# A change to a kernel

A Trainium2 kernel in raw Bass. Each change is traced through the code before it is run; then its result is given, and at the end why.

## The inputs

From the reference program:

~~~python
D_MODEL = 1024
BATCH = 1
SEQ = 1024
DEPTH = 1
DEC_BATCH = 8
DEC_SEQ = 4
PAST_LEN = 1024
PAGE_SIZE = 128
HEAD_DIM = 64
MIX_W = D_MODEL
ATT_W = MIX_W // 2
SB_HEADS = ATT_W // HEAD_DIM
SB_BIAS_INIT = -7.0
CONV_CH = MIX_W - ATT_W
CONV_WIDTH = 31
IN_W = 3 * ATT_W + 2 * CONV_CH
Q_BLOCK = 128
N_EXPERTS = 16
N_EXPERT_GROUPS = 4
EXPERTS_PER_GROUP = N_EXPERTS // N_EXPERT_GROUPS
TOP_K = 2
D_EXPERT = D_MODEL // 2
EPS = 1e-6
kernel_name = 'hymba_stickbreak_conformer_moe_step'
_drawn_inputs = setup_inputs
def setup_inputs(seed: int = 0) -> dict:
    key = jax.random.key(seed)
    ks = jax.random.split(key, 32)
    f32 = jnp.float32
    n_pages = PAST_LEN // PAGE_SIZE
    n_used = DEC_BATCH * n_pages
    n_pool = n_used + n_used // 4
    nrm = lambda k, shape, s: jax.random.normal(k, shape, f32) * s
    page_table = jax.random.permutation(ks[5], n_pool)[:n_used].reshape(DEC_BATCH, n_pages).astype(jnp.int32)
    return {
        'x_prompt': nrm(ks[0], (BATCH, SEQ, D_MODEL), 1.0),
        'x_sample': nrm(ks[1], (DEC_BATCH, DEC_SEQ, D_MODEL), 1.0),
        'cache_k': nrm(ks[2], (DEPTH, n_pool, PAGE_SIZE, SB_HEADS, HEAD_DIM), 1.0),
        'cache_v': nrm(ks[3], (DEPTH, n_pool, PAGE_SIZE, SB_HEADS, HEAD_DIM), 1.0),
        'state_conv': nrm(ks[4], (DEPTH, DEC_BATCH, CONV_WIDTH - 1, CONV_CH), 0.5),
        'page_table': page_table,
        'c_prompt': nrm(ks[6], (BATCH, D_MODEL), 1.0),
        'c_sample': nrm(ks[7], (DEC_BATCH, D_MODEL), 1.0),
        'w_ada': nrm(ks[8], (DEPTH, D_MODEL, 6 * D_MODEL), 0.5 * D_MODEL ** -0.5),
        'b_ada': nrm(ks[9], (DEPTH, 6 * D_MODEL), 0.02),
        'norm_mix': 1.0 + nrm(ks[10], (DEPTH, D_MODEL), 0.05),
        'norm_ffn': 1.0 + nrm(ks[11], (DEPTH, D_MODEL), 0.05),
        'w_in': nrm(ks[12], (DEPTH, D_MODEL, IN_W), D_MODEL ** -0.5),
        'q_norm': 1.0 + nrm(ks[13], (DEPTH, HEAD_DIM), 0.05),
        'k_norm': 1.0 + nrm(ks[14], (DEPTH, HEAD_DIM), 0.05),
        'sb_bias': SB_BIAS_INIT + nrm(ks[25], (DEPTH, SB_HEADS), 0.1),
        'conv_w': nrm(ks[15], (DEPTH, CONV_WIDTH, CONV_CH), CONV_WIDTH ** -0.5),
        'conv_b': nrm(ks[16], (DEPTH, CONV_CH), 0.02),
        'conv_ln_g': 1.0 + nrm(ks[17], (DEPTH, CONV_CH), 0.05),
        'conv_ln_b': nrm(ks[18], (DEPTH, CONV_CH), 0.02),
        'w_out': nrm(ks[19], (DEPTH, MIX_W, D_MODEL), MIX_W ** -0.5),
        'w_router': nrm(ks[20], (D_MODEL, N_EXPERTS), D_MODEL ** -0.5),
        'b_router': nrm(ks[21], (N_EXPERTS,), 0.01),
        'w_gate': nrm(ks[22], (DEPTH, N_EXPERTS, D_MODEL, D_EXPERT), D_MODEL ** -0.5),
        'w_up': nrm(ks[23], (DEPTH, N_EXPERTS, D_MODEL, D_EXPERT), D_MODEL ** -0.5),
        'w_down': nrm(ks[24], (DEPTH, N_EXPERTS, D_EXPERT, D_MODEL), D_EXPERT ** -0.5),
    }
def setup_inputs(seed=0):
    import zlib
    import numpy as np
    out = dict(_drawn_inputs(seed))
    spreads = {}
    factors = {'cache_k': 7.533,
     'cache_v': 5.912,
     'q_norm': 8.0,
     'sb_bias': 6.979,
     'conv_b': 5.156,
     'conv_ln_g': 4.128,
     'conv_ln_b': 8.0}
    for name, (base, spread) in spreads.items():
        noise = np.random.default_rng([zlib.crc32(name.encode()), seed]).standard_normal(out[name].shape)
        drawn = base * np.exp(spread * noise) if base else spread * noise
        out[name] = jnp.asarray(drawn.astype(out[name].dtype))
    for name, factor in factors.items():
        out[name] = (out[name] * factor).astype(out[name].dtype)
    return out
~~~

## The kernel

This version passes the check below. Parts that the changes do not touch are left out, as marked.

~~~python
from contextlib import ExitStack
import concourse.bass as bass
from concourse import mybir
F32 = mybir.dt.float32
BF16 = mybir.dt.bfloat16
I32 = mybir.dt.int32
ALU = mybir.AluOpType
ACT = mybir.ActivationFunctionType
AX_X = mybir.AxisListType.X
P = 128
EPS = 1e-6
NEG = -1.0e30
# ... lines 13 to 18 left out
    def wait(self, back=0):
# ... lines 20 to 25 left out
def decoder_step(nc, x_prompt, x_sample, cache_k, cache_v, state_conv, page_table, c_prompt, c_sample,
# ... lines 27 to 30 left out
    SEQ, D = x_prompt.shape[1:]
# ... lines 32 to 39 left out
    E, _, F = w_gate.shape[1:]
# ... lines 41 to 43 left out
    NTP = SEQ // P
    NT = NTP + 1
    TOK = SEQ + NS
    NPAIR = H // 2
# ... lines 48 to 50 left out
    UR = P // 2
# ... lines 52 to 63 left out
    qT_d = nc.dram_tensor("qT_d", [NPAIR, P, SEQ], F32).ap()
    kT_d = nc.dram_tensor("kT_d", [NPAIR, P, SEQ], F32).ap()
# ... lines 66 to 79 left out
    with ctx:
# ... lines 81 to 93 left out
        before = sb("before", [P, P], BF16)
# ... lines 95 to 151 left out
        bank = ctx.enter_context(nc.psum_tensor("bank", [P, 8, 512], F32))
# ... lines 153 to 176 left out
        GX = TAIL + SEQ
# ... lines 178 to 193 left out
        WIDE = (SEQ, SEQ // 2)
# ... lines 195 to 202 left out
        oT = big[:, O0:].rearrange("p (c n) -> p c n", c=NPAIR)
# ... lines 204 to 330 left out
        names = ("c_in const_in pool_const c_sig c_silu cT_ps cT_sb st_ps st_sb ada_used rows_done late_used "
# ... lines 332 to 334 left out
                 "qk_mm keep_done sig_done scan_done a_done at_ps at_sb pv_mm o_sb w_attn_in w_conv_in "
# ... lines 336 to 340 left out
        S = {n: sem(n) for n in names}
# ... lines 342 to 411 left out
        def stage_pair(eng, pair):
            s = pair % 2
            eng.dma_start(stage[:, s, 0, :], qT_d[pair]).then_inc(stage_in[s], 16)
            eng.dma_start(stage[:, s, 1, :], kT_d[pair]).then_inc(stage_in[s], 16)
            eng.dma_start(stage[:, s, 2, :].rearrange("p (b n) -> p b n", b=NTP),
                          vp_out[:, pair * P:(pair + 1) * P].rearrange("(b p) n -> p b n", p=P))\
                .then_inc(stage_in[s], 16)
        block = ctx.enter_context(nc.Block())
        QB_ORDER = [qb for i in range(NTP // 2) for qb in (NTP - 1 - i, i)]
        U = NPAIR * NTP
        CYCLES = U // 2
        assert NTP == 8 and NPG == 8 and DB == 8 and CYCLES == 2 * DB and KS == 2 * PAGE
        def unit(u):
            return u // NTP, QB_ORDER[u % NTP]
        def keys(u):
            return (QB_ORDER[u % NTP] + 1) * P
        SUB = [(u, b0, min(b0 + 4, QB_ORDER[u % NTP] + 1)) for u in range(U)
               for b0 in range(QB_ORDER[u % NTP] // 4 * 4, -1, -4)]
        assert all([SUB[3 * c + i][0] for i in range(3)] == [2 * c, 2 * c, 2 * c + 1] for c in range(CYCLES))
        def subs_before(u):
            return sum(k < u for k, _, _ in SUB)
        PAGES = {c: (list(range(8)) if c == 0 else list(range(4 * (c + 1), 4 * (c + 2))) if c + 1 < CYCLES else [])
                 for c in range(CYCLES)}
        ROUND = []
        for c in range(CYCLES):
# ... lines 437 to 442 left out
            if c == CYCLES - 2:
                ROUND += [("m", 0)]
        ROUND += [("a", 2 * (3 * CYCLES - 1) + h) for h in range(2)]
        TURN_BANK = {item: 4 + i % 2 for i, item in enumerate(ROUND)}
        @block.sync
        def _(sp):
# ... lines 449 to 534 left out
            def stage_first():
                n = SEQ - P
# ... lines 537 to 621 left out
            def store_h2(t):
# ... lines 623 to 625 left out
                else:
                    sp.dma_start(h2_d[SEQ:TOK, :].rearrange("b (j n) -> j b n", j=4), h2[t % 2][:, 0:AC])\
# ... lines 628 to 656 left out
            for t in range(NT):
                if t == NBT + 2:
                    sp.wait_ge(S["pv_mm"], U)
# ... lines 660 to 740 left out
        def _(pool):
# ... lines 742 to 810 left out
            y_smp = cvT[:, :, SEQ:TOK].rearrange("p c (b n) -> p c b n", b=DB)
# ... lines 812 to 839 left out
            pool.wait_ge(S["pv_mm"], U)
# ... lines 841 to 863 left out
            for s in range(NEB):
                pool.indirect_dma_start(out=xb[:, s, :], out_offset=None, in_=yp, in_offset=rows_at(eo_col[:, s:s + 1]),
                                        bounds_check=SEQ - 1, **FAR).then_inc(xb_in[s], EARLY)
# ... lines 867 to 876 left out
            def gather_out(t, s, cols, before=None):
# ... lines 878 to 886 left out
                pool.indirect_dma_start(out=xb[:, s, :], out_offset=None, in_=yp, in_offset=rows_at(o_col[:, s, 0:1]),
                                        bounds_check=SEQ - 1, **FAR).then_inc(xb_in[s], 16)
# ... lines 889 to 893 left out
            def scatter_prompt(s):
                pool.indirect_dma_start(out=yp, out_offset=rows_at(o_col[:, s, 0:1]), in_=xb[:, s, :], in_offset=None,
                                        bounds_check=SEQ - 1, **FAR).then_inc(out_st[s], 16)
# ... lines 897 to 901 left out
            for s in range(NEB):
                pool.wait_ge(S["e_done"], N0["e_done"] + s + 1)
                pool.indirect_dma_start(out=yp, out_offset=rows_at(eo_col[:, s:s + 1]), in_=ye[:, s, :], in_offset=None,
                                        bounds_check=SEQ - 1, **FAR).then_inc(out_st[s], EARLY)
# ... lines 906 to 940 left out
        def _(act):
# ... lines 942 to 945 left out
            nc.scalar.activation(cT[:, :, 0:1 + DB],
                                 bank[:, 0, 0:KD * 16].rearrange("p (k n) -> p k n", k=KD)[:, :, 0:1 + DB],
                                 ACT.Copy).then_inc(S["cT_sb"], 1)
            act.wait_ge(S["grow_ps"], N0["grow_ps"] + 1)
            nc.scalar.activation(grow, bank[:, 1, 0:AC], ACT.Copy).then_inc(S["grow_sb"], 1)
# ... lines 951 to 957 left out
            def norm_x(t):
                act.wait_ge(S["x_rstd"], t + 1)
                act.wait_ge(S["x_sq"], t + 1)
                nc.scalar.activation(hrow[:, t % 2, :], xt[:, t % 2, :], ACT.Copy,
# ... lines 962 to 975 left out
            def evac_taps():
                act.wait_ge(S["st_ps"], 1)
                nc.scalar.activation(cw[:, :, 0:CW + 3],
                                     bank[:, 7, 0:NCH * 64].rearrange("p (k n) -> p k n", k=NCH)[:, :, 0:CW + 3],
                                     ACT.Copy).then_inc(S["st_sb"], 1)
                nc.scalar.activation(nbb[:, :], bb[:, :], ACT.Copy, scale=-1.0)
                nc.scalar.activation(nbs[:, :], bs[:, :], ACT.Copy, scale=-1.0)
            def evac_state(j):
                act.wait_ge(S["st_ps"], j + 2)
                for ch in range(NCH):
                    nc.scalar.activation(
                        glu_s[:, ch, 4 * j:4 * j + 4, 0:TAIL],
                        bank[:, 7, ch * 120:(ch + 1) * 120].rearrange("p (b n) -> p b n", b=4),
                        ACT.Copy).then_inc(S["st_sb"], 1)
            def evac_post(t):
                if t < NTP:
                    act.wait_ge(S["post_ps"], 3 * t + 1)
                    nc.scalar.activation(glu_x[:, :, TAIL + t * P:TAIL + (t + 1) * P],
                                         bank[:, 7, :].rearrange("p (k n) -> p k n", k=NCH), ACT.Copy)\
                        .then_inc(S["glu_sb"], 1)
                    for j, (dst, done) in enumerate(((qT_t, "q_sb"), (kT_t, "k_sb"))):
# ... lines 997 to 999 left out
                        nc.scalar.activation(dst, bank[:, 5 + j, :], ACT.Copy).then_inc(S[done], 1)
                    if t == NTP - 1:
                        for w, own in ((0, qT_t), (1, kT_t), (2, v_t[:, t % 2, :])):
                            if w < 2:
                                act.wait_ge(S[("q_sb", "k_sb")[w]], NTP)
                            nc.scalar.activation(stage[:, 0, w, SEQ - P:SEQ], own[:, 0:P], ACT.Copy)\
                                .then_inc(S["own_staged"], 1)
                else:
                    act.wait_ge(S["post_ps"], 3 * t + 3)
                    nc.scalar.activation(glu_s[:, :, :, TAIL:],
                                         bank[:, 7, 0:P].rearrange("p (c b n) -> p c b n", c=NCH, b=DB),
                                         ACT.Copy).then_inc(S["glu_sb"], 1)
                    for j, (dst, done) in enumerate(((qTs, "q_sb"), (kTs, "k_sb"))):
                        nc.scalar.activation(dst[:, :, :],
                                             bank[:, 5 + j, 0:P].rearrange("p (k n) -> p k n", k=NPAIR),
                                             ACT.Copy).then_inc(S[done], 1)
# ... lines 1016 to 1022 left out
            for t in range(NTP):
# ... lines 1024 to 1035 left out
                    square_x(t + 2)
                act.wait_ge(S["mm_chunk"], NCHUNK * t + 4)
                if t >= 1:
                    act.wait_ge(S["qk_scaled"], t)
                nc.scalar.activation(sq_t, flat[:, 0:1024], ACT.Square).then_inc(S["qk_sq"], 1)
                if t == 1:
                    evac_state(0)
                act.wait_ge(S["mm_chunk"], NCHUNK * t + 5)
                if t >= 2:
                    act.wait_ge(kv_st[s], 32 * (t // 2))
                nc.scalar.activation(v_t[:, s, :], bank[:, 4 if t >= 1 else 2, :], ACT.Copy).then_inc(S["v_done"], 1)
                if t == 1:
                    evac_state(1)
                if t + 2 < NT:
                    norm_x(t + 2)
            s = NTP % 2
            act.wait_ge(S["mm_chunk"], MM_ALL)
            act.wait_ge(S["glu_done"], NTP - 1)
            nc.scalar.activation(sg_t[:, s, 0:P], bank[:, 3, P:2 * P], ACT.Sigmoid).then_inc(S["sg_done"], 1)
            act.wait_ge(S["qk_scaled"], NTP)
            nc.scalar.activation(sq_t[:, 0:2 * P], bank[:, 0, 0:2 * P], ACT.Square).then_inc(S["qk_sq"], 1)
            nc.scalar.activation(smp_v, bank[:, 0, 2 * P:3 * P], ACT.Copy).then_inc(S["v_done"], 1)
            evac_post(NTP - 1)
            evac_post(NT - 1)
            def sigmoids(i):
                keeps(i)
                sigs(i)
            def keeps(i):
                u, b0, b1 = SUB[i]
                K, w = keys(u), u % 2
                pair, _ = unit(u)
                first = WIDE[w] - K + b0 * P
                n = (b1 - b0) * P
                for h in range(2):
                    act.wait_ge(S["qk_mm"], 2 * i + h + 1)
                    if u >= 2:
                        moved = i % 3 == 0 and u % NTP == 0
                        act.wait_ge(S["a_done"], 2 * (i - 2 if moved else i - 3) + h + 1)
                    nc.scalar.activation(keep[w][h][:, first:first + n], bank[:, 2 * (i % 2) + h, 0:n],
                                         ACT.Sigmoid, scale=-(HD ** -0.5),
                                         bias=nbb[:, 2 * pair + h:2 * pair + h + 1]).then_inc(S["keep_done"], 1)
            def sigs(i):
                u, b0, b1 = SUB[i]
                w = u % 2
                pair, _ = unit(u)
                n = (b1 - b0) * P
                for h in range(2):
                    if u >= 2:
                        act.wait_ge(S["at_ps"], 2 * (i - 3) + h + 1)
                    nc.scalar.activation(sig[w][h][:, b0 * P:b1 * P], bank[:, 2 * (i % 2) + h, 0:n], ACT.Sigmoid,
                                         scale=HD ** -0.5, bias=bb[:, 2 * pair + h:2 * pair + h + 1])\
                        .then_inc(S["sig_done"], 1)
            def evac_aT(i):
                u, b0, b1 = SUB[i]
                if u >= 2:
                    act.wait_ge(S["pv_mm"], u - 1)
                for h in range(2):
                    act.wait_ge(S["at_ps"], 2 * i + h + 1)
                    nc.scalar.activation(aT[u % 2][h][:, b0 * P:b1 * P], bank[:, TURN_BANK["a", 2 * i + h], 0:(b1 - b0) * P],
                                         ACT.Copy).then_inc(S["at_sb"], 1)
            def evac_page(n):
                if n == 0:
                    act.wait_ge(kv_st[0], 32 * (NTP // 2))
                    act.wait_ge(kv_st[1], 32 * (NTP // 2) + 16)
                act.wait_ge(S["kt_ps"], 8 + n + 1)
                act.wait_ge(S["s_mm"], n // NPG)
                g = n % NPG
                nc.scalar.activation(kT[:, :, g * P:(g + 1) * P],
                                     bank[:, TURN_BANK["k", n], :].rearrange("p (c n) -> p c n", c=NPAIR),
                                     ACT.Copy).then_inc(S["kt_act"], 1)
            def sigmoids_s(b):
                act.wait_ge(S["s_mm"], b + 1)
                act.wait_ge(S["s_at"], b)
                act.wait_ge(S["s_a"], b)
                for dst, scale, bias, done in ((keep_s, -(HD ** -0.5), nbs, "s_keep"), (sig_s, HD ** -0.5, bs, "s_sig")):
                    nc.scalar.activation(dst[:, 0:KS], bank[:, 7, 0:KS], ACT.Sigmoid, scale=scale, bias=bias[:, :])\
                        .then_inc(S[done], 1)
                    nc.scalar.activation(dst[3 * NS:, KS:KS + DS], bank[3 * NS:, 7, KS:KS + DS], ACT.Sigmoid,
                                         scale=scale, bias=bias[3 * NS:, :]).then_inc(S[done], 1)
            def evac_o_all(b):
# ... lines 1116 to 1125 stand in the diff
                if j >= 1:
                    act.wait_ge(S["ln_sum2"], N0["ln_sum2"] + j)
                nc.scalar.activation(ln_a[:, :, 0:n], cvT[:, :, c0:c0 + n], ACT.Square).then_inc(S["ln_sq"], 1)
            sigmoids(0)
            for c in range(CYCLES):
                if c in (1, 5, 9):
                    if c == 1:
                        act.wait_ge(S["qkT_st"], 32 * NTP)
                        act.wait_ge(kv_st[1], 32 * (NTP // 2) + 16)
                    else:
                        act.wait_ge(S["pv_mm"], 2 * c - 2)
                    stage_pair(act, (c + 3) // 4)
                keeps(3 * c + 1)
                if c >= 1:
# ... lines 1140 to 1146 stand in the diff
                sigs(3 * c + 2)
                evac_aT(3 * c)
                for n in PAGES[c][2:]:
                    evac_page(n)
# ... lines 1151 to 1158 stand in the diff
                    ln_square(0)
                if c % 2 == 0:
                    sigmoids_s(c // 2)
# ... lines 1162 to 1169 stand in the diff
                if j >= 1:
                    act.wait_ge(S["ln_done"], N0["ln_done"] + j)
                for ch in range(NCH):
                    nc.scalar.activation(ln_b[:, ch, 0:n], cvT[:, ch, c0:c0 + n], ACT.Sigmoid,
                                         scale=cw[:, ch, CW + 1:CW + 2], bias=cw[:, ch, CW + 2:CW + 3])\
                        .then_inc(S["ln_sig"], 1)
            def square(t):
                act.wait_ge(S["x1_done"], N0["x1_done"] + t + 1)
                if 1 <= t < NTP:
                    act.wait_ge(S["x2_var"], N0["x2_var"] + t)
                n, at, squares = (D, 4, sqx) if t < NTP else (AC, 5, ln_s[0])
                nc.scalar.activation(squares[:, 0:n], x1[:, t % 3, 0:n], ACT.Square, accum_out=st[:, at:at + 1])\
                    .then_inc(S["x2_sq"], 1)
            def strip_logits(t):
                n = P if t < NTP else NS
                act.wait_ge(S["lgT_ps"], N0["lgT_ps"] + t + 1)
                if t >= 2:
                    act.wait_ge(S["lg_mm"], t - 1)
                nc.scalar.activation(lgT[:, t % 2, 0:n], lg_strip[:, t % 2, 0:n], ACT.Copy).then_inc(S["lgT_sb"], 1)
            def evac_xe(s):
                act.wait_ge(S["e_xps"], N0["e_xps"] + s + 1)
                for j in range(2):
                    nc.scalar.activation(xeT[:, s, 4 * j:4 * j + 4, :],
                                         bank[:, XE_BANKS[s][j], :].rearrange("p (k n) -> p k n", k=4), ACT.Copy)\
                        .then_inc(S["e_xsb"], 1)
            def early_sigmoid(s):
                act.wait_ge(S["e_gu"], N0["e_gu"] + s + 1)
                nc.scalar.activation(acte[:, s, :], bank[:, EG_BANK[s], :], ACT.Sigmoid).then_inc(S["e_sig"], 1)
            def evac_acte(s):
                act.wait_ge(S["e_aps"], N0["e_aps"] + s + 1)
                nc.scalar.activation(acteT[:, s, :, :], bank[:, EA_BANK[s], :].rearrange("p (k n) -> p k n", k=KF), ACT.Copy)\
                    .then_inc(S["e_asb"], 1)
            ln_gate(0)
            for t in range(NT):
                if t < NTP - 1:
                    square(t)
                if t == NBT:
                    act.wait_ge(S["e_z"], N0["e_z"] + 1)
                    nc.scalar.activation(b_e, b_z, ACT.Exp).then_inc(S["e_exp"], 1)
                if t == NTP - 2:
                    square(NTP - 1)
                    evac_xe(0)
                act.wait_ge(S["h2_ps"], N0["h2_ps"] + t + 1)
                if t < NTP:
                    for j in range(2):
                        nc.scalar.activation(h2T[:, t % 2, 4 * j:4 * j + 4, :],
                                             bank[:, 4 + j, :].rearrange("p (k n) -> p k n", k=4), ACT.Copy)\
                            .then_inc(S["h2T_sb"], 1)
                else:
                    nc.scalar.activation(h2T[:, t % 2, 0:2, :], bank[:, 4, 0:2 * P].rearrange("p (k n) -> p k n", k=2),
                                         ACT.Copy).then_inc(S["h2T_sb"], 2)
                for j, at in LN_AT.items():
                    if t == at:
                        ln_square(j)
                    if t == at + 1:
                        ln_gate(j)
                if t == LN_AT[2] + 1:
                    nc.scalar.activation(st[:, 60:61], mhalf[:, 0:1], ACT.Exp)
                if t == NBT + 1:
                    act.wait_ge(S["e_hot"], N0["e_hot"] + 1)
                    nc.scalar.activation(b_at32, b_at, ACT.Copy).then_inc(S["e_hot32"], 1)
                if t == NTP - 2:
                    square(NTP)
                    evac_xe(1)
                if t < NTP - 1:
                    strip_logits(t)
            strip_logits(NT - 2)
            strip_logits(NT - 1)
            act.wait_ge(S["z_ready"], N0["z_ready"] + 1)
            nc.scalar.activation(r_e, r_z, ACT.Exp).then_inc(S["exp_ready"], 1)
            for s in range(NEB):
                early_sigmoid(s)
            evac_acte(0)
            act.wait_ge(S["hot_ready"], N0["hot_ready"] + 1)
            nc.scalar.activation(at_row32, at_row, ACT.Copy).then_inc(S["row32_ready"], 1)
            act.wait_ge(S["eq_ready"], 1)
            nc.scalar.activation(tile_id[:, :, 0, :], tile_id[:, :, 2, :], ACT.Copy, scale=part[:, 0:1])\
                .then_inc(S["part_ready"], 1)
            evac_acte(1)
            def turned_lo(s):
                nc.scalar.activation(xgT[:, s, 0:4, :],
                                     bank[:, 4, :].rearrange("p (k n) -> p k n", k=4), ACT.Copy)\
# ... lines 1252 to 1260 left out
            def turned_act(t, d):
                act.wait_ge(S["aT_ps"], t + 1)
                act.wait_ge(S["y_mm"], 2 * t + 2)
                nc.scalar.activation(actT[:, d, :, :], bank[:, 4, :].rearrange("p (k n) -> p k n", k=KF), ACT.Copy)\
# ... lines 1265 to 1277 left out
            for hf in range(2):
                act.wait_ge(S["aT_ps"], last + 1 + hf)
                nc.scalar.activation(actT[:, 1, 2 * hf:2 * hf + 2, :],
                                     bank[:, 4 + hf, 2 * P * hf:2 * P * (hf + 1)].rearrange("p (k n) -> p k n", k=2), ACT.Copy)\
                    .then_inc(S["aT_sb"], 1)
        @block.tensor
        def _(pe):
# ... lines 1285 to 1418 left out
                        mm.then_inc(S["mm_chunk"], 1)
                if k == KD - 2:
                    turn_h(1)
            for t in range(1, NTP):
                s = t % 2
                pe.wait_ge(S["hT_sb"], 2 * t + 2)
                for n, (cc, freed) in enumerate(zip(CHUNKS, ("glu_done", "glu_done", "qk_scaled", "qk_scaled",
                                                             "v_done"))):
                    pe.wait_ge(S[freed], t)
                    if cc < 2:
                        pe.wait_ge(S["qk_sq"], t)
                    if cc == 4:
                        pe.wait_ge(S["sg_done"], t)
                        pe.wait_ge(S["v_done"], t)
                    if cc == 2:
                        pe.wait_ge(S["sg_done"], t + 1)
                    for k in range(KD):
                        mm = pe.matmul(bank[:, 4 if cc == 2 else cc, :], hT[:, s, k, :], w_in_sb[:, k, cc * 512:(cc + 1) * 512],
                                       start=(k == 0), stop=(k == KD - 1))
                    mm.then_inc(S["mm_chunk"], 1)
                    if t == 1 and n == 0:
                        turn_taps()
                    if n == 1:
                        turn_post(t - 1)
                    if n == 2:
                        turn_h(t + 1)
                    if t == 1 and n >= 3:
                        turn_state(n - 3)
                    for m in late_chunks(t, n):
                        ada_late(m)
            sample_chunks()
            turn_post(NTP - 1)
            turn_post(NTP)
            pe.wait_ge(S["qk_var"], NT)
            pe.wait_ge(S["late_rows"], NADA - 2)
            pe.wait_ge(S["mm_chunk"], MM_ALL)
            pe.sem_inc(S["kt_ps"], 8)
            pe.sem_inc(S["s_pv"], 1)
            def scores(i):
                u, b0, b1 = SUB[i]
                pair, qb = unit(u)
                s, n = pair % 2, (b1 - b0) * P
                if u % NTP == 0 and b1 > qb:
                    pe.wait_ge(stage_in[s], 48 * (pair // 2 + 1))
                if u == 0:
                    pe.wait_ge(S["own_staged"], N0["own_staged"] + 3)
                if i >= 2:
                    pe.wait_ge(S["sig_done"], 2 * (i - 1))
                own = b1 > qb
                for h in range(2):
                    mm = pe.matmul(bank[:, 2 * (i % 2) + h, 0:n], stage[64 * h:64 * h + 64, s, 0, qb * P:(qb + 1) * P],
                                   stage[64 * h:64 * h + 64, s, 1, b0 * P:b1 * P], start=True, stop=not own)
                    if not own:
                        mm.then_inc(S["qk_mm"], 1)
                if own:
                    for h in range(2):
                        pe.matmul(bank[:, 2 * (i % 2) + h, n - P:n], identb[:, :], causal[:, :],
                                  start=False, stop=True).then_inc(S["qk_mm"], 1)
            def turn_bank_free(item):
                at = ROUND.index(item)
                if at >= 2:
                    kind, n = ROUND[at - 2]
                    if kind == "a":
                        pe.wait_ge(S["at_sb"], n + 1)
                    elif kind == "k":
                        pe.wait_ge(S["kt_act"], n + 1)
                    else:
                        pe.wait_ge(S["ln_cent"], N0["ln_cent"] + 1)
                else:
                    pe.wait_ge(S["q_sb"], NT)
            def turn_a(i):
                u, b0, b1 = SUB[i]
                for h in range(2):
                    pe.wait_ge(S["a_done"], 2 * i + h + 1)
                    turn_bank_free(("a", 2 * i + h))
                    for kb in range(b0, b1):
                        mm = pe.transpose(bank[:, TURN_BANK["a", 2 * i + h], (kb - b0) * P:(kb - b0 + 1) * P],
                                          sig[u % 2][h][:, kb * P:(kb + 1) * P], identf[:, :])
                    mm.then_inc(S["at_ps"], 1)
            def values(u):
# ... lines 1499 to 1509 stand in the diff
            def turn_page(n):
                b, g = n // NPG, n % NPG
                pe.wait_ge(k_in[g], K0 + 16 * (b + 1))
                turn_bank_free(("k", n))
                for p in range(NPAIR):
                    mm = pe.transpose(bank[:, TURN_BANK["k", n], p * P:(p + 1) * P], k_pg[g][:, p * P:(p + 1) * P],
                                      identf[:, :])
                mm.then_inc(S["kt_ps"], 1)
            def scores_s(b):
                pe.wait_ge(S["kt_act"], NPG * (b + 1))
                if b == 0:
                    pe.wait_ge(S["qbd_done"], 1)
                    pe.wait_ge(S["glu_sb"], NT)
                else:
                    pe.wait_ge(S["s_o"], 2 * b)
                for p in range(NPAIR):
                    for j in range(4):
                        pe.matmul(bank[NS * j:NS * (j + 1), 7, 0:KS], q_bd[:, b, p, :], kT[:, p, j * KS:(j + 1) * KS],
                                  start=(p == 0), stop=(p == NPAIR - 1))
                for p in range(NPAIR):
                    pe.matmul(bank[3 * NS:, 7, KS:KS + DS], q_bd[:, b, p, :], kTs[:, p, b * DS:(b + 1) * DS],
                              start=(p == 0), stop=False)
                pe.matmul(bank[3 * NS:, 7, KS:KS + DS], q_of_row[:, :, :].rearrange("p h i -> p (h i)"),
                          causal[0:DS, 0:DS], start=False, stop=True).then_inc(S["s_mm"], 1)
            def turn_a_s(b):
                pe.wait_ge(S["s_a"], b + 1)
                for i in range(2):
                    pe.transpose(bank[:, 7, i * P:(i + 1) * P], sig_s[:, i * P:(i + 1) * P], identf[:, :])
                pe.transpose(bank[0:DS, 7, 2 * P:3 * P], sig_s[:, KS:KS + DS], identf[:, :]).then_inc(S["s_at"], 1)
            def values_s(b):
                pe.wait_ge(S["v_in"], 16 * (NPG + 1) * (b + 1))
                pe.wait_ge(S["s_at_sb"], 2 * (b + 1))
                for g in range(NPG):
                    i, j = g % 2, g // 2
                    for p in range(NPAIR):
                        pe.matmul(bank[NS * p:NS * (p + 1), 7, 0:P], aT_s[:, i * P + NS * j:i * P + NS * (j + 1)],
                                  v_pg[:, g, p * P:(p + 1) * P], start=(g == 0), stop=False)
                for p in range(NPAIR):
                    mm = pe.matmul(bank[NS * p:NS * (p + 1), 7, 0:P], aT_s[0:DS, 2 * P + 3 * NS:3 * P],
                                   v_new[:, p * P:(p + 1) * P], start=False, stop=True)
                mm.then_inc(S["s_pv"], 1)
            def strips_to_o(b):
                pe.wait_ge(S["s_o_all"], b + 1)
                pe.matmul(bank[:, 7, 0:NS], o_all, own_rows[:, :], start=True, stop=True).then_inc(S["s_o_ps"], 1)
            def ln_mean(j, out_bank):
                n = LN_COLS[j][1]
                pe.wait_ge(S["ln_sum"], N0["ln_sum"] + LN_SUMMED[j])
                if j >= 1:
                    pe.wait_ge(S["ln_norm"], N0["ln_norm"] + j)
                pe.matmul(bank[:, out_bank, 0:n], mean_of[:, :], ln_s[j][:, 0:n], start=True, stop=True)\
                    .then_inc(S["ln_mean"], 1)
            pe.wait_ge(S["qk_scaled"], NT)
            pe.wait_ge(S["v_done"], NT)
            scores(0)
            turn_sample_qk()
            for c in range(CYCLES):
                u, b = 2 * c, c // 2
                scores(3 * c + 1)
# ... lines 1568 to 1573 stand in the diff
                elif c >= 2:
                    strips_to_o(b - 1)
                for n in PAGES[c][0:2]:
                    turn_page(n)
# ... lines 1578 to 1585 stand in the diff
                if c % 2 == 0:
                    scores_s(b)
                else:
                    values_s(b)
                if c == CYCLES - 2:
                    turn_bank_free(("m", 0))
# ... lines 1592 to 1599 stand in the diff
                    pe.wait_ge(S["o_sb"], MIX_AT[t])
                    if t >= 2:
                        pe.wait_ge(S["x1_tmp"], N0["x1_tmp"] + t - 1)
                    if t == 0:
                        pe.wait_ge(S["sig_done"], 2 * len(SUB))
                        pe.wait_ge(S["w_attn_in"], 16 + 16 * NPAIR)
                else:
                    pe.wait_ge(S["ln_done"], N0["ln_done"] + t // 4 + 1)
                    if t == 0:
                        pe.wait_ge(S["w_conv_in"], 16 + 16 * NPAIR)
                cat = oT if part == 0 else cvT
                for cc in halves:
                    for k in range(part * NPAIR + ks[0], part * NPAIR + ks[1]):
                        mm = pe.matmul(bank[:, 2 * (t % 2) + cc, :], cat[:, k % NPAIR, t * P:(t + 1) * P],
                                       w_out_sb[:, k, cc * 512:(cc + 1) * 512], start=(k == 0), stop=(k == KD - 1))
                if part == 1 and halves[-1] == 1:
                    mm.then_inc(S["mix_mm"], 1)
            def mix_sample():
                pe.wait_ge(S["x1_tmp"], N0["x1_tmp"] + NTP - 1)
                pe.wait_ge(S["s_o"], 2 * DB)
                pe.wait_ge(S["ln_done"], N0["ln_done"] + 3)
                for k in range(KD):
                    cat = oT if k < NPAIR else cvT
                    for j in range(4):
                        mm = pe.matmul(bank[NS * j:NS * (j + 1), 0, 0:AC], cat[:, k % NPAIR, SEQ:TOK],
                                       w_out_sb[:, k, AC * j:AC * (j + 1)], start=(k == 0), stop=(k == KD - 1))
                mm.then_inc(S["mix_mm"], 1)
            def row_sum():
                pe.wait_ge(S["x2_sq"], N0["x2_sq"] + NT)
                pe.wait_ge(S["e_xsb"], N0["e_xsb"] + 2)
                pe.matmul(bank[:, 1, 0:1], strip_sum[:, :], st[:, 5:6], start=True, stop=True).then_inc(S["row_sum"], 1)
            def ln_var(j):
                pe.wait_ge(S["ln_sum2"], N0["ln_sum2"] + j + 1)
                if j == 0:
                    pe.wait_ge(S["s_o"], 2 * DB)
                for i, (c0, n) in enumerate(LN_BLOCKS[j]):
                    mm = pe.matmul(bank[0:n, 7, i:i + 1], ln_s[j][:, c0:c0 + n], mean_of[:, 0:1], start=True, stop=True)
                mm.then_inc(S["ln_var"], 1)
            def ln_spread(j):
                n = LN_BLOCKS[j][0][1]
                pe.wait_ge(S["ln_diag"], N0["ln_diag"] + LN_DIAGS[j])
                pe.matmul(bank[:, 7, 0:LN_COLS[j][1]], mean_of[0:n, :], ln_d[0:n, 0:LN_COLS[j][1]], start=True, stop=True)\
                    .then_inc(S["ln_bc"], 1)
            def route(t):
                pe.wait_ge(S["h2_done"], N0["h2_done"] + t + 1)
                if t >= 1:
                    pe.wait_ge(S["h2T_sb"], 2 * t)
                for k in range(KD if t < NTP else 2):
                    mm = pe.transpose(bank[:, 4 + k // 4, (k % 4) * P:(k % 4 + 1) * P], h2[t % 2][:, k * P:(k + 1) * P],
                                      identf[:, :])
                mm.then_inc(S["h2_ps"], 1)
            def router_strips(t):
                pe.wait_ge(S["h2T_sb"], 2 * t + 2)
                for i in range(KD // 4):
                    for j in range(4):
                        k = KD // 4 * j + i
                        n, turned = (P, h2T[:, t % 2, k, :]) if t < NTP else \
                            (NS, h2T[:, t % 2, k % 2, NS * (k // 2):NS * (k // 2 + 1)])
                        mm = pe.matmul(lg_strip[NS * j:NS * j + E, t % 2, 0:n], wr[:, k, :], turned,
                                       start=(i == 0), stop=(i == KD // 4 - 1))
                mm.then_inc(S["lgT_ps"], 1)
            def router_sum(t):
                n = P if t < NTP else NS
                pe.wait_ge(S["lgT_sb"], N0["lgT_sb"] + t + 1)
                pe.matmul(bank[0:n, 6, t * E:(t + 1) * E], lgT[:, t % 2, 0:n], strip_sum[:, 0:E], start=True, stop=True)\
                    .then_inc(S["lg_mm"], 1)
            def early_ranks():
                pe.wait_ge(S["e_mask"], N0["e_mask"] + 1)
                pe.wait_ge(S["ln_norm"], N0["ln_norm"] + 3)
                ranks = bank[:, 7, 0:(NBT + 1) * E]
                pe.matmul(ranks, before[:, :], b_maskb, start=True, stop=False)
                for t in range(NBT):
                    mm = pe.matmul(ranks[:, (t + 1) * E:].rearrange("p (t e) -> p t e", e=E), onesb[:, :],
                                   b_maskb[:, t * E:(t + 1) * E].unsqueeze(1).broadcast_to([P, NBT - t, E]),
                                   start=False, stop=(t == NBT - 1))
                mm.then_inc(S["e_rank"], 1)
            def early_slots():
                pe.wait_ge(S["e_hot"], N0["e_hot"] + 1)
                for t in range(NBT):
                    pe.matmul(bank[:, 7, 128:128 + 2 * NEB].rearrange("p (w n) -> p w n", w=2), b_at[:, t, :], b_id[:, t, :, :],
# ... lines 1680 to 1781 left out
            def to_slots(out, rows, cols, split):
                for a in range(2 * NT):
                    n = cols(a).shape[-1]
                    for half, c0, c1 in ((slice(0, UR), 0, split), (slice(UR, P), split, n)):
                        mm = pe.matmul(out[half, :, 0:c1 - c0], rows[:, a, :], cols(a)[:, :, c0:c1],
# ... lines 1787 to 1805 left out
            def gate_or_up(s, w, k0, k1, held=None):
                w_sb = (wg_sb, wu_sb)[w]
                held = held or (w_sb[:, 0, :, :], w_sb[:, 1, :, :])
                for k in range(k0, k1):
                    for x in range(2):
                        half = slice(UR * x, UR * (x + 1))
                        mm = pe.matmul(bank[half, 2 * s + w, :], xgT[:, s, k, half], held[x][:, k, :],
# ... lines 1813 to 1818 left out
            def down(s, w):
                for k in range(KF):
                    for x in range(2):
                        half = slice(UR * x, UR * (x + 1))
                        mm = pe.matmul(bank[half, 6 + w, :], actT[:, s, k, half], wd_sb[:, x, k, w * 512:(w + 1) * 512],
# ... lines 1824 to 1876 left out
            def last_up(hf, k0, k1):
                f = slice(F // 2 * hf, F // 2 * (hf + 1))
                for k in range(k0, k1):
                    for x in range(2):
                        half = slice(UR * x, UR * (x + 1))
                        mm = pe.matmul(bank[half, LAST_UP[hf], f], xgT[:, 1, k, half], wu_sb[:, x, k, f],
# ... lines 1883 to 1889 left out
            def last_down(hf, w):
                for k in (2 * hf, 2 * hf + 1):
                    for x in range(2):
                        half = slice(UR * x, UR * (x + 1))
                        mm = pe.matmul(bank[half, 6 + w, :], actT[:, 1, k, half], wd_sb[:, x, k, w * 512:(w + 1) * 512],
# ... lines 1895 to 1913 left out
        def _(dve):
# ... lines 1915 to 1946 left out
            def early_rows(hf):
                half = slice(P * hf, P * hf + P)
                dve.wait_ge(S["ada_used"], 2 * KD * (hf + 1))
                dve.wait_ge(S["grow_sb"], N0["grow_sb"] + 1)
                c.put(V.tensor_copy(mrow[:, 0, half], bank[:, 5 * hf, 0:P]))
                V.scalar_tensor_tensor(mrow[:, 1, half], bank[:, 5 * hf, P:2 * P], 1.0, grow[:, half], ALU.add, ALU.mult)\
# ... lines 1953 to 1960 left out
            def conv_taps(pair, chs, t0, t1):
                n0 = pair * 2 * P
                if t0 == 0:
                    dve.wait_ge(S["glu_sb"], 2 * pair + 2)
# ... lines 1965 to 2098 left out
            def evac_o_s(b):
                dve.wait_ge(S["s_o_ps"], b + 1)
                own = bank[:, 7, 0:NPAIR * 2 * DS].rearrange("p (c n) -> p c n", c=NPAIR)
                for hh in range(2):
                    pp = slice(64 * hh, 64 * hh + 64)
                    V.tensor_copy(oT[pp, :, SEQ + b * DS:SEQ + (b + 1) * DS], own[pp, :, DS * hh:DS * hh + DS])\
                        .then_inc(S["s_o"], 1)
            def conv_tap(tap):
                n0 = SEQ - 2 * P
                for ch in range(NCH):
                    out, x = cvT[:, ch, n0:SEQ], glu_x[:, ch, n0 + tap:SEQ + tap]
# ... lines 2110 to 2125 left out
            TAPS_BY = [max(cy, min(2 * cy - 4, CYCLES + cy - 6)) for cy in range(CYCLES + 1)]
            assert TAPS_BY[-1] == CW - 5
            for cy in range(CYCLES):
# ... lines 2129 to 2141 left out
                if cy == CYCLES - 1:
# ... lines 2143 to 2148 left out
                if cy == CYCLES - 2:
# ... lines 2150 to 2362 left out
            def early_combine(s):
# ... lines 2364 to 2366 left out
                for h in range(2):
                    half = slice(512 * h, 512 * (h + 1))
                    c.put(V.tensor_tensor(ye[:, s, half], bank[:, EY_BANK[s] + h, :], gate_row[:, 0, half], ALU.mult))
# ... lines 2370 to 2496 left out
            def experts_of(n, held):
                ends = r_cmp[:, 0:2 * n * E].rearrange("p (x t e) -> p x t e", x=2, e=E)
                for x, unit in ((0, r_au), (1, r_bu)):
                    m = min(n, unit.shape[1])
                    c.wait(back=2)
                    c.put(V.tensor_tensor(ends[:, x, 0:m], row(r_end, m, E),
                                          unit[:, 0:m].unsqueeze(2).broadcast_to([P, m, E]), ALU.is_le))
# ... lines 2504 to 2573 left out
            for half, n in ((slice(0, UR), MT), (slice(UR, P), MB)):
                c.put(V.tensor_copy(r_tok[half, 0:n], bank[half, 2, 0:n]))
            for half, n in ((slice(0, UR), MT), (slice(UR, P), MB)):
                c.wait(back=1)
                c.put(V.scalar_tensor_tensor(r_tok[half, 0:n], bank[half, 2, MT:MT + n], float(P), r_tok[half, 0:n],
# ... lines 2579 to 2582 left out
            c.put(V.tensor_scalar(r_smp, r_tok, float(SEQ + P), None, ALU.is_ge))
# ... lines 2584 to 2586 left out
            c.put(V.tensor_scalar(r_t2, r_tok, float(SEQ + P), FAR_ROW, ALU.is_lt, ALU.mult))
            c.put(V.scalar_tensor_tensor(r_far, r_tok, -float(P), r_far, ALU.add, ALU.add))
            c.wait(back=1)
            c.put(V.scalar_tensor_tensor(r_t2, r_tok, -float(SEQ + P), r_t2, ALU.add, ALU.add))
# ... lines 2591 to 2617 left out
            def combine(t, d, nth):
                dve.wait_ge(S["y_mm"], 2 * t + 6)
                dve.wait_ge(grow_in[d], 16 * nth)
                for h in range(2):
                    half = slice(512 * h, 512 * (h + 1))
                    c.put(V.tensor_tensor(y_t[:, d, half], bank[:, 6 + h, :], gate_row[:, d, half], ALU.mult))
# ... lines 2624 to 2654 left out
            for h in range(2):
                half = slice(512 * h, 512 * (h + 1))
                dve.wait_ge(S["y_mm"], 2 * last + 5 + h)
                settle(dve)
                c.put(V.tensor_tensor(y_t[:, 1, half], bank[:, 6 + h, :], gate_row[:, 1, half], ALU.mult))
                c.wait()
                V.tensor_tensor(xb[:, 1, half], y_t[:, 1, half], xb[:, 1, half], ALU.add).then_inc(S["y_done"], 1)
# ... lines 2662 to 2688 left out
~~~

## The check

Each version is built for the chip and then run in the instruction-level simulator with its race detector on. The run must end, and the outputs must be finite and agree with the reference within bounds. A version can fail by a data race, a semaphore race, a deadlock, NaN or inf, wrong values, a read of memory that it has not written, or a refusal by the build. The simulator fills memory that was never written with NaN and refuses most reads of bytes that still belong to an earlier tile.

## Change 1, to the kernel above

~~~diff
--- before.py
+++ after.py
@@ -1116,10 +1116,13 @@
                 act.wait_ge(S["s_pv"], b + 2)
                 act.wait_ge(S["s_o_ps"], b)
                 nc.scalar.activation(o_all, bank[:, 7, 0:P], ACT.Copy).then_inc(S["s_o_all"], 1)
-            def evac_o(u):
-                pair, qb = unit(u)
-                act.wait_ge(S["pv_mm"], u + 1)
-                nc.scalar.activation(oT[:, pair, qb * P:(qb + 1) * P], bank[:, 6, 0:P], ACT.Copy).then_inc(S["o_sb"], 1)
+            def evac_o(c):
+                pair, lo = unit(2 * c + 1)
+                hi = unit(2 * c)[1]
+                blocks = oT[:, pair, 0:SEQ].rearrange("p (b n) -> p b n", n=P)
+                act.wait_ge(S["pv_mm"], 2 * c + 2)
+                nc.scalar.activation(blocks[:, lo:hi + 1:hi - lo, :], bank[:, 6, 0:2 * P].rearrange("p (b n) -> p b n", n=P),
+                                     ACT.Copy).then_inc(S["o_sb"], 2)
             def ln_square(j):
                 c0, n = LN_COLS[j]
                 act.wait_ge(S["ln_cent"], N0["ln_cent"] + j + 1)
@@ -1140,7 +1143,7 @@
                     evac_aT(3 * c - 1)
                 sigs(3 * c + 1)
                 if c >= 1:
-                    evac_o(2 * c - 2)
+                    evac_o(c - 1)
                 keeps(3 * c + 2)
                 for n in PAGES[c][0:2]:
                     evac_page(n)
@@ -1151,8 +1154,6 @@
                 evac_aT(3 * c + 1)
                 if c + 1 < CYCLES:
                     keeps(3 * c + 3)
-                if c >= 1:
-                    evac_o(2 * c - 1)
                 if c + 1 < CYCLES:
                     sigs(3 * c + 3)
                 else:
@@ -1162,8 +1163,7 @@
                 else:
                     evac_o_all(c // 2)
             evac_aT(3 * CYCLES - 1)
-            evac_o(U - 2)
-            evac_o(U - 1)
+            evac_o(CYCLES - 1)
             def ln_gate(j):
                 c0, n = LN_COLS[j]
                 act.wait_ge(S["ln_norm"], N0["ln_norm"] + j + 1)
@@ -1499,11 +1499,12 @@
                 pair, qb = unit(u)
                 s = pair % 2
                 pe.wait_ge(S["at_sb"], 2 * subs_before(u + 1))
-                if u >= 1:
+                if u % 2 == 0 and u >= 2:
                     pe.wait_ge(S["o_sb"], u)
+                half = 1 if qb >= NTP // 2 else 0
                 for kb in range(qb + 1):
                     for h in range(2):
-                        mm = pe.matmul(bank[64 * h:64 * h + 64, 6, 0:P],
+                        mm = pe.matmul(bank[64 * h:64 * h + 64, 6, half * P:(half + 1) * P],
                                        stage[:, s, 2, kb * P + 64 * h:kb * P + 64 * h + 64],
                                        aT[u % 2][h][:, kb * P:(kb + 1) * P], start=(kb == 0), stop=(kb == qb))
                 mm.then_inc(S["pv_mm"], 1)
@@ -1568,6 +1569,7 @@
                 if c >= 1:
                     turn_a(3 * c - 1)
                     values(u - 2)
+                    values(u - 1)
                 scores(3 * c + 2)
                 if c % 2 == 1:
                     turn_a_s(b)
@@ -1578,8 +1580,6 @@
                 if c + 1 < CYCLES:
                     scores(3 * c + 3)
                 turn_a(3 * c)
-                if c >= 1:
-                    values(u - 1)
                 for n in PAGES[c][2:]:
                     turn_page(n)
                 turn_a(3 * c + 1)
@@ -1592,8 +1592,8 @@
                     ln_mean(0, TURN_BANK["m", 0])
             turn_a(3 * CYCLES - 1)
             values(U - 2)
+            values(U - 1)
             strips_to_o(DB - 1)
-            values(U - 1)
             MIX_AT = {t: max(u for u in range(U) if unit(u)[1] == t) + 1 for t in range(NTP)}
             def mix(t, part, halves=(0, 1), ks=(0, NPAIR)):
                 if part == 0:
~~~

### Trace

1. The hunks, in order.
   - ACT `evac_o(u)` becomes `evac_o(c)`. One copy moves `bank[:, 6, 0:256]` into two 128-column blocks of `oT`. It waits `pv_mm >= 2c+2` and increments `o_sb` by 2.
   - In ACT cycle c, the call after `sigs(3c+1)` is now `evac_o(c - 1)`.
   - The later call `evac_o(2c-1)` in the cycle is gone.
   - The two tail calls become `evac_o(CYCLES - 1)`.
   - PE `values(u)` waits on `o_sb` only for even u >= 2, and writes columns `half*P:(half+1)*P` of bank 6.
   - PE `values(u - 1)` moves from after `turn_a(3c)` to right after `values(u - 2)`.
   - At the tail, `values(U-1)` moves ahead of `strips_to_o(DB-1)`.

2. Unit numbers. `QB_ORDER` is 7,0,6,1,5,2,4,3. Unit 2c has qb in {7,6,5,4} and unit 2c+1 has qb in {0,1,2,3}. Since NTP is even, both have pair `2c // 8`. Does the half agree with the block? In `values`, qb >= 4 gives half 1 and the others half 0. In `evac_o`, `lo` comes from the odd unit and `hi` from the even one. The slice `lo:hi+1:hi-lo` is 0:8:7, 1:7:5, 2:6:3 or 3:5:1. Each names exactly lo and hi under ordinary slicing. Index 0 of the source is columns 0:128 (half 0, lo) and index 1 is 128:256 (half 1, hi), so they agree.

3. Shapes and legality. `oT[:, pair, 0:SEQ]` is [128, 1024], and its rearrangement is [128, 8, 128]. The strided slice is [128, 2, 128], and so is the bank view. Both operands take their partitions from dim 0 and step along the partition afterwards. The source is 256 fp32 columns, 1 KiB inside one bank. ScalarE may read PSUM. The `oT` columns at SEQ and above, written by DVE `evac_o_s`, lie outside the range.

4. Does the second group's `start` spoil the first result? `values(2c-2)` finishes all its kb before `values(2c-1)` issues `start=(kb == 0)` in the same bank and quadrants. The Trainium skill's PSUM page says that `first_mm` clears the bits of the whole 2 KiB bank but not the data, and harms only a group still open. The first group gets no later matmul, so its sums stay. Inside a unit, h=0 writes partitions 0:64 and h=1 writes 64:128, which are separate quadrants. Both groups begin with their own start, so nothing is added to old data.

5. Bank 6 between PE and ACT. At cycle 1, `values(0)` and `values(1)` run, bringing `pv_mm` to 2. `evac_o(0)` waits 2 and raises `o_sb` to 2. At cycle 2, `values(2)` waits `o_sb >= 2`, so the copy has completed before the write. `values(3)` has no wait of its own, but follows that wait on the PE queue. At cycle 8, `values(14)` waits 14, and `evac_o(0..6)` gives 14. At the tail, `values(30)` waits 30, given by `evac_o(14)` in ACT cycle 15; `evac_o(15)` waits 32. Could ACT read while `values(2c-1)` writes? It waits for `pv_mm >= 2c`, which is met only by that unit's completed last matmul. No collision is possible here.

6. First use of bank 6. `values(0)` now writes columns 128:256, where `evac_post` read k earlier. It waits `at_sb >= 2*subs_before(1) = 4`. Those increments come from `evac_aT(0)` and `evac_aT(1)`, behind the `evac_post` copies on ACT's FIFO queue; the engine-attached increments follow completion. The bank is as free as it was for columns 0:128.

7. Reuse of `aT`. `evac_aT(i)` waits `pv_mm >= u - 1`. For i=3c, u=2c, the threshold 2c-1 needs `values(2c-2)`, the last reader of `aT[0]`. For i=3c+2, u=2c+1, the threshold 2c needs `values(2c-1)`, the last reader of `aT[1]`. PE order still raises `pv_mm` one unit at a time, so both thresholds mean the same units.

8. Does moving `values(2c-1)` forward close a cycle? It waits `at_sb >= 2*subs_before(2c) = 6c`, the increments through `evac_aT(3c-1)`. In ACT cycle c that call stands after `keeps(3c+1)`.
   - `keeps(3c+1)` needs `scores(3c+1)`, already issued, and `a_done` up to 6c-2. `turn_a(3c-1)`, just ahead on PE, already waits up to 6c.
   - `evac_aT(3c-1)` needs `pv_mm >= 2c-2`, reached in PE cycle c-1, and `at_ps` up to 6c from that same `turn_a`.
   - ACT's end of cycle c-1 is also newly required. With c-1=2b, `sigmoids_s(b)` needs `s_mm >= b+1` from `scores_s(b)` in that PE cycle, `s_at >= b` from `turn_a_s(b-1)`, and the earlier batch's `s_a`. With c-1=2b+1, `evac_o_all(b)` needs `s_pv >= b+2`: the initial increment plus b+1 calls, all issued. Its `s_o_ps >= b` comes from `strips_to_o(b-1)` in an earlier cycle.
   None of the visible PE producers stands after the moved call.

9. The new wait on ACT. `evac_o(c-1)` waits `pv_mm >= 2c` before `keeps(3c+2)`. PE can reach it after `evac_aT(3c-1)`, which ACT has passed. `values(2c-2)` needs `o_sb >= 2c-2`, raised in the previous ACT cycle. Had `values(2c-1)` stayed after `scores(3c+3)` and `turn_a(3c)`, ACT would have blocked it through `sig_done`, but the hunk moves it ahead.

10. Middle trip, c=5. ACT begins with `pv_mm >= 8` before `stage_pair(2)` overwrites slot 0. `values(7)`, the last reader of pair 0, ran in PE cycle 4. At c=9 the threshold 16 comes from `values(15)` in cycle 8. At c=1 no `pv_mm` wait is involved.

11. Tail. PE runs `turn_a(47)`, `values(30)`, `values(31)`, `strips_to_o(7)`. Could `values(31)`, waiting `at_sb >= 96`, hold `strips_to_o(7)` in a cycle with `ln_square(0)`? `strips_to_o(7)` already needs `s_o_all >= 8`, and ACT's `evac_o_all(7)` stands after `ln_square(0)`. The only further ACT item is `evac_aT(47)`, fed by `turn_a(47)` and by `pv_mm >= 30`. Both precede, so this closes.

12. Other users of `o_sb`. `mix(t, 0)` waits `MIX_AT[t]`, whose maximum is 32. Increments of 2 reach 32 in total, and an odd threshold such as 31 is met only at 32, after both blocks are written. ACT alone raises `o_sb`. Pool and SP wait `pv_mm >= U`, still 32.

13. `oT` timing. Block lo is now written earlier in the cycle. For c=1 this is at the same instruction that already wrote block 7, after ACT's waits on `qkT_st` and `kv_st[1]`. What else shared that part of `big` is in omitted lines, as are DVE's cycle lines; neither printed text nor the diff shows a conflict.

14. Weighing. The counts, halves, banks and queue orders all agree. The riskiest new access is the 256-column ACT read of bank 6 against the unguarded write by the odd unit. It is closed by `act.wait_ge(S["pv_mm"], 2 * c + 2)` on one side and by the even unit's `pe.wait_ge(S["o_sb"], u)` on the other. The forecast is a pass, with a small remainder for the omitted layout of `big`.

Verdict before the run: it passes the check (chance of passing: 92 in 100).

### Result

The version passed the check. It also gave the right result on a Trainium2 chip.

## Why change 1 passed

A near version failed with a data race:

~~~text
PsumBankConflict: PSUM bank conflict (core 0): PE WRITE(bank) and the earlier Activation READ(bank) both use PSUM bank 6, partitions 0-31, and nothing orders them: the earlier instruction is Activation instruction #195 and engine PE is only synchronized with Activation instructions through #192.
Prior Instruction I-2469 : ACT Activation wait:S[pv_mm]>=1 out=[dt.float32@big_set+21248:[[24576, 128], [1, 128]]] in=[dt.float32@bank_set+3072:[[4096, 128], [1, 128]], 0, 1, 0] func=ActivationFunctionType.Copy  update:S[o_sb]++1
[cut]
~~~

From that version to this one (the hunks that bear on the fault; 3 others are left out):

~~~diff
--- before.py
+++ after.py
@@ -1117,9 +1117,11 @@
                 act.wait_ge(S["s_o_ps"], b)
                 nc.scalar.activation(o_all, bank[:, 7, 0:P], ACT.Copy).then_inc(S["s_o_all"], 1)
-            def evac_o(u):
-                pair, qb = unit(u)
-                act.wait_ge(S["pv_mm"], u + 1)
-                nc.scalar.activation(oT[:, pair, qb * P:(qb + 1) * P], bank[:, 6, u % 2 * P:(u % 2 + 1) * P], ACT.Copy)\
-                    .then_inc(S["o_sb"], 1)
+            def evac_o(c):
+                pair, lo = unit(2 * c + 1)
+                hi = unit(2 * c)[1]
+                blocks = oT[:, pair, 0:SEQ].rearrange("p (b n) -> p b n", n=P)
+                act.wait_ge(S["pv_mm"], 2 * c + 2)
+                nc.scalar.activation(blocks[:, lo:hi + 1:hi - lo, :], bank[:, 6, 0:2 * P].rearrange("p (b n) -> p b n", n=P),
+                                     ACT.Copy).then_inc(S["o_sb"], 2)
             def ln_square(j):
                 c0, n = LN_COLS[j]
@@ -1142,5 +1144,5 @@
                 sigs(3 * c + 1)
                 if c >= 1:
-                    evac_o(2 * c - 2)
+                    evac_o(c - 1)
                 keeps(3 * c + 2)
                 for n in PAGES[c][0:2]:
@@ -1501,9 +1500,10 @@
                 s = pair % 2
                 pe.wait_ge(S["at_sb"], 2 * subs_before(u + 1))
-                if u >= 2:
-                    pe.wait_ge(S["o_sb"], u - 1)
+                if u % 2 == 0 and u >= 2:
+                    pe.wait_ge(S["o_sb"], u)
+                half = 1 if qb >= NTP // 2 else 0
                 for kb in range(qb + 1):
                     for h in range(2):
-                        mm = pe.matmul(bank[64 * h:64 * h + 64, 6, u % 2 * P:(u % 2 + 1) * P],
+                        mm = pe.matmul(bank[64 * h:64 * h + 64, 6, half * P:(half + 1) * P],
                                        stage[:, s, 2, kb * P + 64 * h:kb * P + 64 * h + 64],
                                        aT[u % 2][h][:, kb * P:(kb + 1) * P], start=(kb == 0), stop=(kb == qb))
~~~

The easiest place to break is bank 6 between two `values` calls. The odd unit no longer waits on `o_sb`, while ACT reads what the even unit wrote. The rule comes from the message and from the Trainium skill's PSUM page: a PE write and an ACT read in one bank and quadrant must be ordered, whichever columns they touch.

`act.wait_ge(S["pv_mm"], 2 * c + 2)` holds the single copy until both units have finished. `pe.wait_ge(S["o_sb"], u)` on even u then holds the next pair until that copy has completed, and the odd unit follows on the PE queue.

The near version copied after each unit. Its message shows an ACT read at `bank_set+3072`, which is 6 * 512, behind `S[pv_mm]>=1`: the old `evac_o(0)` reading columns 0:128. Its `values(1)` skipped `if u >= 2` and wrote columns 128:256 of the same bank, so it is likely the unordered PE write; the message is cut before naming that instruction. Separate columns did not help.

The other risk is deadlock, since ACT now waits for `pv_mm` 2c before `keeps(3c+2)`. `values(u - 1)` directly after `values(u - 2)` meets that wait. The second unit's `start` clears bits but no data, and the first group is already closed.

The trace in hindsight. The forecast was right. Step 5 decided it, with both semaphore counts correct; step 4 closed the `start` question.

Step 9 has a false clause: "ACT would have blocked it through `sig_done`". `scores(3c+3)` waits `sig_done >= 2(3c+2) = 6c+4`, and `sigs(3c+1)`, which stands before `evac_o(c - 1)` on ACT, already brings it to 6c+4. A block, if any, would have to come through other waits, such as `kt_act` for a turn bank; the round order is left out and no run shows that variant.

Step 13 rested on the left-out layout of `big` and left-out DVE lines; the result settles that doubt for this version.

To carry over. When two PSUM results come to share one bank and one copy, check that the copy waits for the last writer of the pair and that the next pair's first write waits for the copy. Separate columns in a bank order nothing.
